# A change to a kernel

A Trainium2 kernel in raw Bass. Each change is traced through the code before it is run; then its result is given, and at the end why.

## The inputs

From the reference program:

~~~python
D_MODEL = 1024
BATCH = 1
SEQ = 256
DEPTH = 2
MEM_LEN = 256
N_BRANCHES = 4
MIX_WIDTH = D_MODEL // N_BRANCHES
HEAD_DIM = 64
MIX_HEADS = MIX_WIDTH // HEAD_DIM
NSA_CMP_LEN = 32
NSA_CMP_STRIDE = 16
NSA_SLC_LEN = 64
NSA_TOP_N = 8
NSA_WINDOW = 512
Q_BLOCK = 128
FORCE_BONUS = 1e4
N_BUCKETS = 32
MAX_DISTANCE = 128
RET_CHUNK = 128
ROPE_BASE = 10000.0
RET_NORM_EPS = 1e-5
RWKV_DECAY_LORA = 32
RWKV_AAA_LORA = 32
RWKV_GATE_LORA = 64
RWKV_GN_EPS = 64e-5
RWKV_SIZES = (MIX_WIDTH, MIX_WIDTH, MIX_WIDTH, RWKV_DECAY_LORA, RWKV_AAA_LORA, RWKV_GATE_LORA)
RWKV_COLS = sum(RWKV_SIZES)
CONV_WIDTH = 3
XA_HEADS = 4
XA_HEAD_DIM = D_MODEL // XA_HEADS
D_FF = 4 * D_MODEL
IN_SIZES = (MIX_WIDTH, 6 * HEAD_DIM, 3 * MIX_HEADS, 4 * MIX_WIDTH, RWKV_COLS, 3 * MIX_WIDTH, N_BRANCHES * D_MODEL)
IN_COLS = sum(IN_SIZES)
RMS_EPS = 1e-6
NEG_INF = -1e30
DEPTH_2 = 1
D_MIX = D_MODEL
SB_HEAD_DIM = 64
D_SB = D_MIX // 2
SB_HEADS = D_SB // SB_HEAD_DIM
BLOCK_Q = 128
LRU_BLOCKS = 4
def setup_inputs(seed=0):
    out = dict(first_inputs(seed))
    for name, value in second_inputs(seed + 1).items():
        if name != "x":
            out[name + "_2"] = value
    return out
def setup_inputs(seed=0):
    import zlib
    import numpy as np
    out = dict(_drawn_inputs(seed))
    spreads = {}
    factors = {'nsa_cmp_pe': 4.692,
     'ret_norm_g': 5.121,
     'rwkv_w2': 3.081,
     'rwkv_a0': 2.768,
     'rwkv_k_k': 5.525,
     'rwkv_k_a': 4.495,
     'rwkv_ln_g': 5.468,
     'rwkv_ln_b': 5.367,
     'ln_xa_pre': 2.763,
     'ln_xa_post': 2.814,
     'ln_mlp_pre': 2.766,
     'ln_mlp_post': 2.922,
     'q_norm_g_2': 8.0,
     'k_norm_g_2': 6.375,
     'lru_conv_b_2': 6.573,
     'lru_wa_2': 2.692,
     'lru_ba_2': 22.869,
     'lru_bx_2': 8.0,
     'conf_dw_b_2': 5.305,
     'conf_ln_g_2': 4.628,
     'conf_ln_b_2': 64.0,
     'conf_pw_b_2': 6.47,
     'norm2_g_2': 4.125}
    for name, (base, spread) in spreads.items():
        noise = np.random.default_rng([zlib.crc32(name.encode()), seed]).standard_normal(out[name].shape)
        drawn = base * np.exp(spread * noise) if base else spread * noise
        out[name] = jnp.asarray(drawn.astype(out[name].dtype))
    for name, factor in factors.items():
        out[name] = (out[name] * factor).astype(out[name].dtype)
    return out
~~~

## The kernel

This version passes the check below. Parts that the changes do not touch are left out, as marked.

~~~python
import collections
import itertools
import math
from contextlib import ExitStack
import numpy as np
import concourse.bass as bass
from concourse import mybir
F32 = mybir.dt.float32
FR = mybir.dt.float32r
ALU = mybir.AluOpType
ACT = mybir.ActivationFunctionType
AX = mybir.AxisListType
MUL, ADD, SUB, MAX = ALU.mult, ALU.add, ALU.subtract, ALU.max
# ... lines 14 to 36 left out
PAR2_COLS = Cols([("qg", 1), ("kg", 1), ("cw", 8), ("cb", 2),
                   ("wa", 256), ("wx", 256), ("ba", 2), ("bx", 2), ("lam", 2), ("db", 2),
                   ("lng", 2), ("lnb", 2), ("pw", 512), ("pb", 2), ("og", 8), ("rt", 288)])
GAINS = ("ln_mix_post", "ln_xa_post", "ln_mlp_post", "ln_mix_pre", "ln_mem", "ln_xa_pre", "ln_mlp_pre")
def shape_constants():
# ... lines 42 to 92 left out
    for nm, v in (("eps6", 1e-6), ("eps5", 1e-5), ("eps64", 64e-5), ("tiny", 1e-36)):
        put(nm, np.full((128, 1), v, np.float32))
# ... lines 95 to 140 left out
class Seq:
    def __init__(self, eng=None):
        self.e, self.seen = eng, {}
    def wait_ge(self, sem, value):
        if value > self.seen.get(sem.name, 0):
            self.seen[sem.name] = value
            if self.e is not None:
                self.e.wait_ge(sem, value)
    def matmul(self, o, a, b, start, stop, skip_group_check=False):
        return Nothing() if self.e is None else self.e.matmul(o, a, b, start=start, stop=stop,
                                                              skip_group_check=skip_group_check)
    def transpose(self, o, a, ident):
        return Nothing() if self.e is None else self.e.transpose(o, a, ident)
    def activation(self, o, a, f, bias=0.0, scale=1.0, accum_out=None):
        if self.e is None:
            return Nothing()
        if accum_out is None:
            return self.e.activation(o, a, f, bias=bias, scale=scale)
        return self.e.activation(o, a, f, bias=bias, scale=scale, accum_out=accum_out)
    def tensor_tensor(self, o, a, b, op):
        return Nothing() if self.e is None else self.e.tensor_tensor(o, a, b, op)
    def tensor_scalar(self, o, a, s1, s2, op0, op1=None):
        if self.e is None:
            return Nothing()
        if op1 is None:
            return self.e.tensor_scalar(o, a, s1, None, op0)
        return self.e.tensor_scalar(o, a, s1, s2, op0, op1)
    def scalar_tensor_tensor(self, o, a, s, b, op0, op1):
        return Nothing() if self.e is None else self.e.scalar_tensor_tensor(out=o, in0=a, scalar=s, in1=b,
                                                                            op0=op0, op1=op1)
    def tensor_tensor_scan(self, o, a, b, s, op0, op1):
        return Nothing() if self.e is None else self.e.tensor_tensor_scan(o, a, b, s, op0, op1)
    def tensor_copy(self, o, a):
        return Nothing() if self.e is None else self.e.tensor_copy(o, a)
    def tensor_reduce(self, o, a, op):
        return Nothing() if self.e is None else self.e.tensor_reduce(o, a, AX.X, op)
    def reciprocal(self, o, a):
        return Nothing() if self.e is None else self.e.reciprocal(o, a)
    def memset(self, o, v):
        return Nothing() if self.e is None else self.e.memset(o, v)
    def dma_start(self, o, a):
        return Nothing() if self.e is None else self.e.dma_start(o, a)
# ... lines 183 to 201 left out
        b, before = self.take(name)
# ... lines 203 to 210 left out
def build(nc, W, CW, CS, CO, PR, PR2, GB, x_in, mem_in, out, scratch, bias_d, gate_d):
    ctx = ExitStack()
    with ctx:
# ... lines 214 to 218 left out
        X = sb("resid", 2048)
# ... lines 220 to 235 left out
        psum = ctx.enter_context(nc.psum_tensor("psum", [128, 8, 512], F32))
        def sem(name):
            return ctx.enter_context(nc.semaphore(name))
        s_pe, s_act, s_dve, s_pool = sem("tensor_done"), sem("scalar_done"), sem("vector_done"), sem("pool_done")
# ... lines 240 to 245 left out
        P, A, V, G = Count(s_pe), Count(s_act), Count(s_dve), Count(s_pool)
        engines = (P, A, V, G)
        banks = collections.defaultdict(int)
# ... lines 249 to 264 left out
        Xv = X[:, :].rearrange("p (t d) -> p t d", t=2)
        hTv, axv = pair8(ht), pair8(ax)
# ... lines 267 to 269 left out
        def half(b, q=None):
            v = psum[:, b, :].rearrange("p (q n) -> p q n", q=2)
            return v if q is None else v[:, q, :]
# ... lines 273 to 278 left out
        def rows_of(e):
            return slice(64 * e, 64 * e + 64)
# ... lines 281 to 296 left out
        def norm_place():
            n = Place()
            n.junk, n.rs, n.xn = al(1024), al(8), al(2, 1024)
# ... lines 300 to 303 left out
        for l in range(2):
# ... lines 305 to 369 left out
            L.mem, L.junk, L.rs, L.tmp, L.rs2 = al(2, 1024), al(1024), al(8), al(1024), al(8)
            L.nxa = Place()
            L.nxa.junk, L.nxa.rs, L.nxa.xn = L.junk, L.rs2, L.mem
            L.nmem = L.nxa
            L.gb = al(1024)
# ... lines 375 to 380 left out
            L.rl, L.sq = al(2, 256), al(2, 256)
            L.gb2, L.rs3, L.tmp3 = al(1024), al(8), al(1024)
# ... lines 383 to 390 left out
        b2.rec = [al(2, 256) for _ in range(5)] + [al(2, 8), al(4)]
        b2.cnf = [al(2, 256), al(2, 256), al(1, 256)]
        b2.q = [b2.rec[3], b2.rec[4]]
        b2.sq, b2.rb = b2.rec[1], b2.rec[2]
# ... lines 395 to 407 left out
        mo.n2.junk = al(1024)
        mo.n2.rs = al(8)
# ... lines 410 to 463 left out
        def tensor(pe, branch):
# ... lines 465 to 497 left out
            def proj(rhs, *name):
# ... lines 499 to 501 left out
                for q in range(n):
                    cs = slice(128 * q, 128 * q + 128)
# ... lines 504 to 507 left out
            def proj_rows(rhs, *name):
# ... lines 509 to 511 left out
                for t in range(2):
                    ts = slice(128 * t, 128 * t + 128)
# ... lines 514 to 532 left out
            def tok_out(lhs, *name, between=None, ready=None):
# ... lines 534 to 536 left out
                def part(u, j, i, t, ks=range(4)):
                    ts = slice(128 * t, 128 * t + 128)
# ... lines 539 to 561 left out
            def rows_part(rhs, i, *name):
                u, wh, wl = unit()
                for t in range(2):
                    if i == 0:
                        bank(*name, t, keep=True)
                    ts = slice(128 * t, 128 * t + 128)
# ... lines 568 to 576 left out
            def filler(l):
                todo = fill_list()
                def fill(n=1):
                    for _ in range(n):
                        what = todo.pop(0)
                        if what[0] == "v":
                            proj_rows(hTv, *what, l)
                        else:
                            proj(hTv, *what, l)
                return fill
            pe.wait_ge(s_const, 16)
            for l in range(2):
# ... lines 589 to 596 left out
                if l == 0:
                    warm(4)
                    pe.wait_ge(s_dve, V["mix", l])
                    proj(hTv, "kcks", l)
# ... lines 601 to 606 left out
                if l:
                    pe.wait_ge(s_dve, V["mix", l])
                    proj(hTv, "kcks", l)
                proj(hTv, "q", l)
                proj(hTv, "kw", l)
                if l == 0:
                    warm(4)
                proj_rows(hTv, "vg", l)
# ... lines 615 to 677 left out
                for nm, rws in (("w2", slice(0, 32)), ("a2", slice(32, 64)), ("g2", slice(64, 128))):
# ... lines 679 to 691 left out
                for j in range(2):
                    two = [bank("att", 2 * j + e, l) for e in range(2)]
                    pe.wait_ge(s_dve, V["rk", l])
                    for c, o in ((0, slice(0, 256)), (128, slice(256, 384))):
# ... lines 696 to 720 left out
                def within(n):
                    two = pair("M", n, l)
                    for i, (nm, c) in enumerate(M_PAIRS[n]):
                        lt = L.bP if nm[1] == "b" else L.kP
                        rt = L.aP if nm[0] == "a" else L.rP
                        cs = slice(128 * c, 128 * c + 128)
                        for j in range(2):
                            o = slice(256 * i + 128 * j, 256 * i + 128 * j + 128)
                            for e in range(2):
                                es = rows_of(e)
                                ins = mm(psum[:, two[e], o], [(lt[es, j, cs], rt[es, j, cs])])
# ... lines 732 to 812 left out
                for j in range(2):
                    js = slice(128 * j, 128 * j + 128)
                    ins = mm(psum[:, b, js], [(L.tm["b"][:, 0, js], L.Ub[:, js]), (L.tm["k"][:, 0, js], L.tm["v"][:, 0, js])])
# ... lines 816 to 830 left out
                for m in BRANCHES:
                    u, wh, wl = unit()
                    for jj in range(4):
                        b = bank("merge", m, jj, l)
                        pe.wait_ge(s_dve, V["oT", m, l])
                        for q in range(2):
                            cs = slice(256 * jj + 128 * q, 256 * jj + 128 * q + 128)
# ... lines 838 to 842 left out
                tok_out(hTv, "mixout", l, between=lambda: norm(L.mem, "mem", l), ready=("merged", l))
# ... lines 844 to 850 left out
                for g in range(4):
                    proj(hTv, "qx", g, l)
# ... lines 853 to 881 left out
                tok_out(hTv, "xout", l, ready=("ox", l))
                norm(L.nxa.xn, "mlp", l, idle=12)
                P.mark("mlp start", l)
                pe.wait_ge(s_dve, V["mlp", l])
                acc = {(t, j): bank("mlpout", l, t, j, keep=True) for t in range(2) for j in range(2)}
                def up(g):
                    for i in (0, 2):
                        proj(hTv, "up", g, i, l)
                def down(g):
                    two = {}
                    for t, j in ((0, 0), (0, 1), (1, 0), (1, 1)) if g == 7 else ((0, 0), (1, 0), (0, 1), (1, 1)):
# ... lines 893 to 896 left out
                        ts = slice(128 * t, 128 * t + 128)
# ... lines 898 to 900 left out
                        ins.then_inc(s_pe, P("mlpout", l, t, j))
# ... lines 902 to 922 left out
            def scores(hg):
# ... lines 924 to 926 left out
                for c, o in ((0, slice(0, 256)), (128, slice(256, 384))):
# ... lines 928 to 970 left out
            for i in (0, 2):
                proj(hTv, "bq", i)
                if i:
                    keys_var(0)
                proj(hTv, "bk", i)
                pe.wait_ge(s_dve, V["qsq", i])
                stats(b2.sq, "qvar", i)
            proj(hTv, "cvl")
            keys_var(2)
            proj(hTv, "cgt")
            rows_part(hTv, 0, "vv")
            scores(0)
            scores(1)
            rows_part(hTv, 1, "vv")
            scores(2)
            proj(hTv, "zx")
            sums(0)
            sums(1)
            proj(hTv, "xg")
            taps(0)
            pe.wait_ge(s_dve, V["xr"])
            for nm in ("wa", "wx"):
                b = bank(nm)
                for j in range(2):
                    ins = mm(half(b, j), [(R(nm)[:, 128 * j:128 * j + 128], b2.rec[0][:, j, :])])
# ... lines 996 to 1006 left out
            group_norm(1, 2, b2.rec[3])
# ... lines 1008 to 1031 left out
            rt = R("rt").rearrange("p (k n) -> p k n", k=8)
            b = bank("logits")
            for t in range(2):
                pe.wait_ge(s_act, A["hf", t])
                pe.wait_ge(s_dve, V["hf", t])
                ins = mm(psum[:, b, 64 * t:64 * t + 36], [(mo.hf[:, k, 128 * t:128 * t + 128], rt[:, k, :]) for k in range(8)])
# ... lines 1038 to 1049 left out
            def few():
# ... lines 1051 to 1101 left out
                def scatter(e):
                    pe.wait_ge(s_act, A["SE", e])
                    pe.wait_ge(s_act, A["YE", e])
                    for t in range(2):
                        for j in range(2):
                            js = slice(64 * j, 64 * j + 64)
                            ins = pe.matmul(psum[:, 2 * t + j, :], mo.SE[e % 3][js, t, :], mo.YE[e % 2][js, :], e == 0, e == 31)
# ... lines 1109 to 1144 left out
            def many():
                def expert_in(e):
                    four = [weights() for _ in range(4)]
                    for n, nm in enumerate(("dg", "du")):
                        for i in (0, 2):
                            b = bank(nm, e, i)
                            for q in range(2):
                                cs = slice(128 * (i + q), 128 * (i + q) + 128)
# ... lines 1153 to 1157 left out
                def expert_out(e):
                    for j in range(2):
                        u, w = weights()
                        for t in range(2):
                            ts = slice(128 * t, 128 * t + 128)
# ... lines 1163 to 1174 left out
        def scalar(ac, branch):
            now = {"unit": 0, "split": 0}
            def act(o, a, f, *name, bias=0.0, scale=1.0, acc=None, after=True):
                if after:
                    ac.wait_ge(s_act, A.n)
                ac.activation(o, a, f, bias, scale, acc).then_inc(s_act, A(*name))
            def copy(o, a, *name):
                act(o, a, ACT.Copy, *name)
            def gone(*name):
                freed[name] = (A, A.n)
            def unit():
                u = now["unit"]
                now["unit"] = u + 1
                while now["split"] <= min(u + LOOK, n_units - 1):
                    upper()
            def upper():
                v = now["split"]
                now["split"] = v + 1
                if whole(v):
                    return
                ac.wait_ge(s_w[slot_at[v]], landed[v])
                if before(v) >= 0:
                    ac.wait_ge(s_pe, P["unit", before(v)])
                act(parts(v)[0], raw(v), ACT.Copy, "hi", v, after=False)
            def norm(src, n, t, *name, after=None):
                for j in range(2):
                    if after:
                        ac.wait_ge(s_dve, V[(*after, "x", t, j)])
                    act(n.junk[:, 512 * j:512 * j + 512], src[:, t, 512 * j:512 * j + 512], ACT.Square, *name, "sq", t, j,
                        acc=n.rs[:, 2 * t + j:2 * t + j + 1], after=False)
                ac.wait_ge(s_dve, V[(*name, "ms", t)])
                act(n.rs[:, 6 + t:7 + t], n.rs[:, 2 * t + 1:2 * t + 2], ACT.Sqrt, *name, "rt", t, bias=n.rs[:, 4 + t:5 + t],
                    scale=1.0 / 1024)
            def norm_cut(dst, t, *name):
                for j in range(2):
# ... lines 1210 to 1219 stand in the diff
                    scale=1.0 / 1024)
            def root(o, eps, scale, *name):
                ac.wait_ge(s_pe, P[name])
                act(o, half(banks[name]), ACT.Sqrt, *name, bias=C(eps), scale=scale)
                gone(*name)
            def inverse_root(o, eps, scale, *name):
                ac.wait_ge(s_pe, P[name])
                act(o, half(banks[name]), ACT.Ln, *name, "log", bias=C(eps), scale=scale, after=False)
                gone(*name)
                act(o, o, ACT.Exp, *name, scale=-0.5)
            ac.dma_start(Xv, x_in.rearrange("b (t p) d -> p (b t) d", t=2)).then_inc(s_x, 16)
            ac.dma_start(cst[:, :], CS).then_inc(s_const, 16)
            ac.dma_start(par[:, :], PR).then_inc(s_par, 16)
            ac.dma_start(arena[:, 0:896], CO[:, 0:896]).then_inc(s_once, 16)
            ac.wait_ge(s_x, 16)
            for l in range(2):
                L = layers[l]
                if l == 0:
                    for t in range(2):
                        norm(Xv, L.nmix, t, "mix", l)
                    upper()
                    ac.wait_ge(s_const, 16)
                    ac.wait_ge(s_par, 16)
                    ac.wait_ge(s_once, 16)
                    ac.wait_ge(s_pe, P["rowb"])
                    copy(m0.rowb[0:4, :], psum[0:4, banks["rowb",], :], "rowb")
                    gone("rowb")
                    for t in range(2):
                        norm_cut(hTv, t, "mix", l)
                    for _ in range(LOOK):
                        upper()
                    ac.wait_ge(s_bias, 16)
# ... lines 1252 to 1348 left out
                for nm, dst, o in (("w2", L.lw, 0), ("a2", L.aa, 2), ("g2", L.gg, None)):
                    ac.wait_ge(s_pe, P[nm, l])
                    if o is None:
                        copy(dst, half(banks[nm, l]), nm, l)
                    else:
                        for j in range(2):
                            act(dst[:, j, :], half(banks[nm, l], j), ACT.Tanh, nm, l, scale=0.5, bias=L.hb[:, o + j:o + j + 1])
# ... lines 1356 to 1393 left out
                def take(dst, *name):
                    ac.wait_ge(s_pe, P[(*name, l)])
                    v = psum[:, banks[(*name, l)], 0:256]
                    copy(dst, v if name[0] != "y" else v.rearrange("p (a n) -> p a n", a=2), *name, l)
                    gone(*name, l)
                take(L.Rb, "R", 0)
                fill()
                take(L.Ub, "Ub", 0)
                fill()
                take(L.yT[:, :, 0:128], "y", 0)
                fill()
                take(L.Rb, "R", 1)
                fill()
                take(L.Ub, "Ub", 1)
                fill()
                take(L.yT[:, :, 128:256], "y", 1)
                fill()
                fill()
                unit()
                ac.wait_ge(s_dve, V["ysq", l])
                inverse_root(L.yrb, "eps64", 1.0 / 64, "yvar", l)
                ac.wait_ge(s_dve, V["yout", l])
                copy(oT[2][0], L.t1, "oT2", l)
                ac.wait_ge(s_pe, P["mix end", l])
                for m in range(3):
                    unit()
                for jj in range(4):
                    js = slice(2 * jj, 2 * jj + 2)
                    ac.wait_ge(s_dve, V["sum", jj, l])
                    act(hTv[0][:, js, :], L.Gt[:, 8 * BRANCHES[0] + 2 * jj:8 * BRANCHES[0] + 2 * jj + 2, :], ACT.Copy, "merged", jj, l,
                        scale=0.5)
                unit()
                unit()
                ac.wait_ge(s_mem, 16 * (l + 1))
                for t in range(2):
                    norm(L.mem, L.nmem, t, "mem", l)
# ... lines 1430 to 1439 stand in the diff
                    copy(L.kx[:, 2 * g:2 * g + 2, :], half(banks["kx", g, l]), "kx", g, l)
                    gone("kx", g, l)
                ac.wait_ge(s_dve, V["merged", 3, l])
                norm(Xv, L.nxa, 1, "xa", l, after=("mixout", l))
                for g in range(KEYS):
                    keys(g)
                for t in range(2):
                    norm_cut(hTv, t, "xa", l)
                for g in range(KEYS, 4):
                    keys(g)
                for g in range(4):
                    unit()
                    ac.wait_ge(s_pe, P["qx", g, l])
                    copy(L.qx[:, 2 * g:2 * g + 2, :], half(banks["qx", g, l]), "qx", g, l)
                    gone("qx", g, l)
                for t in range(2):
                    for hp in range(2):
                        i = 4 * t + 2 * hp
                        ac.wait_ge(s_dve, V["sxmax", t, hp, l])
                        for e in range(2):
                            act(L.pr[:, i + e, :], half(banks["sx", t, hp, l], e), ACT.Exp, "sxexp", l, bias=L.f[:, i + e, 1:2],
                                scale=1.0 / 16, acc=L.f[:, i + e, 2:3])
                        gone("sx", t, hp, l)
                def values(j):
                    for t in range(2):
                        key = ("vx", j, l, t)
                        ac.wait_ge(s_pe, P[key])
                        copy(L.vx[:, t, 512 * j:512 * j + 512], psum[:, banks[key], :], *key)
                        gone(*key)
                unit()
                unit()
                values(0)
                unit()
                for mc in range(2):
                    for h in range(4):
                        key = ("pxT", mc, h, l)
                        ac.wait_ge(s_pe, P[key])
                        copy(L.pxT[:, 4 * mc + h, :], psum[:, banks[key], 0:256], *key)
                        gone(*key)
                unit()
                values(1)
                for h in range(4):
                    ac.wait_ge(s_pe, P["ox", h, l])
# ... lines 1483 to 1491 stand in the diff
                unit()
                ac.wait_ge(s_pe, P["mlp start", l])
                ac.wait_ge(s_dve, V["mlp", l])
                def up(g):
                    for i in (0, 2):
                        unit()
                        ac.wait_ge(s_pe, P["up", g, i, l])
                        if g or i:
                            ac.wait_ge(s_dve, V["hh", g if i else g - 1, 0 if i else 2, l])
                        act(L.rl, half(banks["up", g, i, l]), ACT.Relu, "up", g, i, l)
                        gone("up", g, i, l)
                        ac.wait_ge(s_dve, V["sq", g, i, l])
                        if g >= 2:
                            ac.wait_ge(s_pe, P["down", g - 2, l])
                        copy(hh[g % 2][0][:, i:i + 2, :], L.sq, "hh", g, i, l)
                up(0)
                for g in range(8):
                    if g < 7:
                        up(g + 1)
                        unit()
# ... lines 1512 to 1520 stand in the diff
                unit()
            ac.wait_ge(s_pe, P["b2 start"])
            ac.wait_ge(s_dve, V["b2 start"])
            ac.wait_ge(s_par2, 16)
            xr, t1, t2, t3, aL, sm, hbv = b2.rec
            cu, ct1, ct2 = b2.cnf
            def keeps(hg):
                zs, sp_ = b2.st[hg % 3]
                ac.wait_ge(s_dve, V["zs", hg])
                act(sp_, zs, ACT.Abs, "abs", hg)
                act(sp_, sp_, ACT.Exp, "keep exp", hg, scale=-1.0)
                act(sp_, sp_, ACT.Ln, "keep", hg, bias=C("ones")[:, 0:1])
            def weights(hg):
                wt = b2.st[hg % 3][0]
                ac.wait_ge(s_dve, V["logw", hg])
                act(wt, wt, ACT.Exp, "wts", hg)
            def take_ya(hg):
                ac.wait_ge(s_pe, P["ya", hg])
                copy(b2.yc[0][:, hg, :], psum[:, banks["ya", hg], 0:256], "ya", hg)
                gone("ya", hg)
            def group_root(i, n, rn):
                ac.wait_ge(s_pe, P["gn", i])
                ac.wait_ge(s_dve, V["gnsq", i])
                act(rn[:, 0, :], psum[:, banks["gn", i], 0:256], ACT.Sqrt, "gn", i, bias=C("eps6"), scale=1.0 / (128 * n))
                gone("gn", i)
            def group_cut(i, n):
                q = (0, 4, 6)[i]
                ac.wait_ge(s_dve, V["gnout", i])
                copy(axv[0][:, q:q + n, :], b2.yc[i], "ynorm", i)
            def keys_root(i):
                ac.wait_ge(s_pe, P["kvar", i])
                act(flat(b2.rk[:, i // 2]), psum[:, banks["kvar", i], 0:8], ACT.Sqrt, "rk", i, bias=C("eps6"), scale=1.0 / 64)
# ... lines 1553 to 1598 left out
            for nm, dst, o in (("wa", t1, 0), ("wx", t2, 2)):
                ac.wait_ge(s_pe, P[nm])
                for j in range(2):
                    act(dst[:, j, :], half(banks[nm,], j), ACT.Tanh, nm, scale=0.5, bias=hbv[:, o + j:o + j + 1])
# ... lines 1603 to 1636 left out
            for t in range(2):
                norm(Xv, mo.n2, t, "n2", after=("bout",))
# ... lines 1639 to 1650 left out
            def store(*name):
                ac.wait_ge(s_dve, V[name])
                ac.dma_start(out.rearrange("b (t p) d -> p (b t) d", t=2), Xv).then_inc(s_out, 16)
                ac.wait_ge(s_out, 16)
            def few():
# ... lines 1656 to 1684 left out
                for t in range(2):
                    ac.wait_ge(s_dve, V["few", t])
                    ac.dma_start(out[0, 128 * t:128 * t + 128, :], Xv[:, t, :]).then_inc(s_out, 16)
# ... lines 1688 to 1697 left out
        def vector(ve, branch):
            now = {"unit": 0, "split": 0}
            def tt(o, a, b, op, *name, after=True):
                if after:
                    ve.wait_ge(s_dve, V.n)
                ve.tensor_tensor(o, a, b, op).then_inc(s_dve, V(*name))
            def ts(o, a, s1, s2, op0, op1, *name, after=True):
                if after:
                    ve.wait_ge(s_dve, V.n)
                ve.tensor_scalar(o, a, s1, s2, op0, op1).then_inc(s_dve, V(*name))
            def stt(o, a, s, b, op0, op1, *name, after=True):
                if after:
                    ve.wait_ge(s_dve, V.n)
                ve.scalar_tensor_tensor(o, a, s, b, op0, op1).then_inc(s_dve, V(*name))
            def copy(o, a, *name):
                ve.wait_ge(s_dve, V.n)
                ve.tensor_copy(o, a).then_inc(s_dve, V(*name))
# ... lines 1715 to 1717 left out
            def rec(o, a, *name):
                ve.wait_ge(s_dve, V.n)
                ve.reciprocal(o, a).then_inc(s_dve, V(*name))
            def mset(o, v, *name):
                ve.wait_ge(s_dve, V.n)
                ve.memset(o, v).then_inc(s_dve, V(*name))
            def scan(o, a, b, *name):
                ve.wait_ge(s_dve, V.n)
                ve.tensor_tensor_scan(o, a, b, 0.0, MUL, ADD).then_inc(s_dve, V(*name))
            def gone(*name):
                freed[name] = (V, V.n)
            def lower(dst, src, *name):
                tt(dst[1], src, dst[0].bitcast(F32), SUB, *name)
            def unit():
                u = now["unit"]
                now["unit"] = u + 1
                while now["split"] <= min(u + LOOK, n_units - 1):
                    lower_part()
            def lower_part():
                v = now["split"]
                now["split"] = v + 1
                if whole(v):
                    return
                hi, lo = parts(v)
                ve.wait_ge(s_act, A["hi", v])
                tt(lo, raw(v), hi.bitcast(F32), SUB, "lo", v, after=False)
            def norm(src, n, t, *name):
                ve.wait_ge(s_act, A[(*name, "sq", t, 0)])
                ts(n.rs[:, 4 + t:5 + t], n.rs[:, 2 * t:2 * t + 1], 1.0 / 1024, 1e-6, MUL, ADD, *name, "ms", t)
                ve.wait_ge(s_act, A[(*name, "rt", t)])
                rec(n.rs[:, 6 + t:7 + t], n.rs[:, 6 + t:7 + t])
                ve.wait_ge(s_gain, 16 * (gain_of["".join(map(str, name))] + 1))
                for j in range(2):
# ... lines 1751 to 1776 stand in the diff
            for l in range(2):
                L = layers[l]
                if l == 0:
                    for t in range(2):
                        norm(Xv, L.nmix, t, "mix", l)
                    lower_part()
                    ve.wait_ge(s_const, 16)
                    ve.wait_ge(s_par, 16)
                    ve.wait_ge(s_once, 16)
                    for t in range(2):
                        norm_cut(hTv, t, "mix", l)
                    for _ in range(LOOK):
                        lower_part()
                    for h in range(4):
                        ve.wait_ge(s_pe, P["bias", h])
                        tt(m0.bm[:, h, :], psum[:, banks["bias", h], 0:384], m0.causal, ADD, "bias")
                        gone("bias", h)
                    ve.wait_ge(s_bias, 16)
                V.mark("norm end", l)
                ve.wait_ge(s_pe, P["norm end", l])
                todo = fill_list()
                def fill(n=1):
                    for _ in range(n):
                        kind, *i = todo.pop(0)
                        unit()
                        if kind == "g":
                            ve.wait_ge(s_act, A["g", l])
                            stt(L.gs, L.gth, 1.0, half(banks["g", l]), ADD, MUL, "gs", l)
                            gone("g", l)
                        elif kind == "u":
                            mset(L.u[:, :, 0:2], 0.0)
                            ve.wait_ge(s_pe, P["u", l])
# ... lines 1809 to 1817 left out
                for e in range(2):
                    es = slice(64 * e, 64 * e + 64)
# ... lines 1820 to 1829 left out
                def scores(br):
                    for t in range(2):
# ... lines 1832 to 1836 left out
                        for hp in range(2):
                            hs = slice(2 * hp, 2 * hp + 2)
                            ve.wait_ge(s_hank, 48 + 16 * l)
                            stt(Sp[:, hs, :], across(two)[:, :, 256 * hp:256 * hp + nk], 0.125, L.bm[:, hs, mo_:mo_ + nk],
# ... lines 1841 to 1846 left out
                def shares(br):
                    for t in range(2):
                        Sp, f = L.S[br, t]
                        ve.wait_ge(s_act, A["sexp", br, t, l])
                        rec(f[:, :, 3:4], f[:, :, 2:3])
# ... lines 1852 to 1865 left out
                for e in range(2):
                    stt(by_row(Sv)[:, e], psum[:, two[e], 0:128].rearrange("p (a n) -> p a n", n=32)[:, :, 0:15], 0.125,
# ... lines 1868 to 1874 left out
                rec(st[:, :, 1:2], st[:, :, 1:2])
                for t in range(2):
                    ts4 = slice(4 * t, 4 * t + 4)
                    stt(st[:, ts4, 1:2], gtv[:, t, :, 0:1], C("rowf")[:, t:t + 1], st[:, ts4, 1:2], MUL, MUL)
# ... lines 1879 to 1884 left out
                for i in (6, 2, 3, 0, 1, 4, 5):
                    stt(L.zf[:, i, :], L.zf[:, i, :], R(f"mu{l}")[:, i:i + 1], L.zr[:, i, 1:257], MUL, ADD, "zf", l)
# ... lines 1887 to 1926 left out
                stt(L.k2, L.t1, 1.0, L.k, ADD, MUL)
# ... lines 1928 to 1932 left out
                stt(L.kk, L.t2, 1e12, L.kk, ALU.min, MUL)
# ... lines 1934 to 1945 left out
                stt(L.rcen, half(banks["rmean", l]), -1.0 / 64, L.ro, MUL, ADD)
# ... lines 1947 to 1955 left out
                stt(L.aP.rearrange(f4, c=2), L.kk.rearrange(f4, c=2), -1.0, L.Eq, MUL, MUL, "aP", l)
# ... lines 1957 to 1995 left out
                for i in range(1, 7):
# ... lines 1997 to 2010 left out
                    if i == 2:
                        cv, xt = R(f"conv{l}"), L.conv
                        for j in range(2):
                            ts(xt[:, j, :], L.u[:, j, 0:256], cv[:, j:j + 1], None, MUL, None)
                            for k in (1, 2):
                                stt(xt[:, j, :], L.u[:, j, k:k + 256], cv[:, 2 * k + j:2 * k + j + 1], xt[:, j, :], MUL, ADD)
# ... lines 2017 to 2022 left out
                for j in range(2):
                    stt(L.Ms[:, j, :], psum[:, banks["Ms", l], 128 * j:128 * j + 128], L.midv[:, j, 0, 4:5], C("bones"), MUL, MUL)
# ... lines 2025 to 2029 left out
                stt(L.t1, half(banks["ymean", l]), -1.0 / 64, L.yT, MUL, ADD)
# ... lines 2031 to 2033 left out
                def merge(m, jj):
# ... lines 2035 to 2037 left out
                    stt(gsl, gsl, 1.0, half(banks["merge", m, jj, l]), ADD, MUL, "merge", m, jj, l, after=False)
# ... lines 2039 to 2061 left out
                def low(jj):
                    js = slice(2 * jj, 2 * jj + 2)
                    ve.wait_ge(s_act, A["merged", jj, l])
                    stt(hTv[1][:, js, :], first[:, js, :], 0.5, hTv[0][:, js, :].bitcast(F32), MUL, SUB, "merged", jj, l, after=False)
                for jj in range(4):
                    js = slice(2 * jj, 2 * jj + 2)
                    merge(BRANCHES[3], jj)
                    ve.wait_ge(s_pool, G["sum", BRANCHES[2], jj, l])
                    tt(first[:, js, :], first[:, js, :], L.Gt[:, 8 * BRANCHES[3] + 2 * jj:8 * BRANCHES[3] + 2 * jj + 2, :], ADD,
# ... lines 2071 to 2077 left out
                    norm(L.mem, L.nmem, t, "mem", l)
                for t in range(2):
                    norm_cut(axv, t, "mem", l)
                unit()
                post(L.gb, 3 * l + 1, L.rs, L.tmp, 0, "mixout", l)
                norm(Xv, L.nxa, 0, "xa", l)
                unit()
                post(L.gb, 3 * l + 1, L.rs, L.tmp, 1, "mixout", l)
                norm(Xv, L.nxa, 1, "xa", l)
                for g in range(KEYS):
                    unit()
                for t in range(2):
                    norm_cut(hTv, t, "xa", l)
                for g in range(KEYS, 8):
                    unit()
                for t in range(2):
                    for hp in range(2):
                        i = 4 * t + 2 * hp
                        ve.wait_ge(s_pe, P["sx", t, hp, l])
                        red(L.f[:, i:i + 2, 0:1], half(banks["sx", t, hp, l]), MAX)
                        ts(L.f[:, i:i + 2, 1:2], L.f[:, i:i + 2, 0:1], -1.0 / 16, None, MUL, None, "sxmax", t, hp, l)
                unit()
                ve.wait_ge(s_act, A["sxexp", l])
                rec(L.f[:, :, 3:4], L.f[:, :, 2:3])
                tt(L.pr, L.pr, wide(L.f[:, :, 3:4], 256), MUL, "px", l)
                for g in range(1, 4):
                    unit()
                for h in range(4):
                    ve.wait_ge(s_act, A["ox", h, l])
                    lower(tuple(x[:, 2 * h:2 * h + 2, :] for x in hTv), half(banks["ox", h, l]), "ox", h, l)
                    gone("ox", h, l)
                for _ in range(3):
                    unit()
# ... lines 2111 to 2118 stand in the diff
                def up(g):
                    for i in (0, 2):
                        unit()
                        ve.wait_ge(s_act, A["up", g, i, l])
                        tt(L.sq, L.rl, L.rl, MUL, "sq", g, i, l)
                        ve.wait_ge(s_act, A["hh", g, i, l])
                        lower(tuple(x[:, i:i + 2, :] for x in hh[g % 2]), L.sq, "hh", g, i, l)
                up(0)
                for g in range(8):
                    if g < 7:
                        up(g + 1)
                        unit()
                        unit()
                unit()
                n, name = (layers[1].nmix, ("mix", 1)) if l == 0 else (b2.n1, ("n1",))
# ... lines 2134 to 2141 stand in the diff
            ve.wait_ge(s_pe, P["b2 start"])
            ve.wait_ge(s_par2, 16)
            xr, t1, t2, t3, aL, sm, hbv = b2.rec
            cu, ct1, ct2 = b2.cnf
            lam = R("lam").unsqueeze(2)
            def logits(hg):
                zs = b2.st[hg % 3][0]
                if hg >= 3:
                    ve.wait_ge(s_pe, P["ya", hg - 3])
                ve.wait_ge(s_pe, P["z", hg])
                for e in range(2):
                    b = banks["z", hg, e]
                    for t, c0, c1 in ((0, 0, 256), (1, 256, 384)):
                        c = 2 * (hg % 2) + e
                        stt(zs[:, e, c0:c1], psum[:, b, c0:c1], b2.rk[:, hg // 2, t, c:c + 1], b2.never[:, c0:c1], MUL, ADD,
                            "zs", hg)
                    gone("z", hg, e)
            def log_keep(hg):
                zs, lk = b2.st[hg % 3]
                ve.wait_ge(s_act, A["keep", hg])
                stt(lk, zs, 0.0, lk, MAX, ADD, "lk", hg)
            def log_weight(hg):
                zs = b2.st[hg % 3][0]
                for e in range(2):
                    ve.wait_ge(s_pe, P["cum", hg, e])
                    tt(zs[:, e, :], zs[:, e, :], psum[:, banks["cum", hg, e], 0:384], SUB)
                    gone("cum", hg, e)
                ts(zs, zs, 0.0, None, ALU.min, None, "logw", hg)
            def group_norm(i, n, rn):
                ve.wait_ge(s_act, A["gn", i])
                rec(rn[:, 0, :], rn[:, 0, :])
                q = (0, 4, 6)[i]
                for j in range(n):
                    stt(b2.yc[i][:, j, :], b2.yc[i][:, j, :], R("og")[:, q + j:q + j + 1], rn[:, 0, :], MUL, MUL, "gnout", i)
# ... lines 2176 to 2182 left out
            stt(b2.qg[:, 0:1], R("qg"), 0.125, R("kg"), MUL, MUL)
# ... lines 2184 to 2187 left out
            stt(sm[:, :, 0:1], lam, -1.0, lam, MUL, ALU.min, "sm0")
            for i in (0, 2):
                unit()
                ve.wait_ge(s_act, A["bq", i])
                tt(b2.sq, b2.q[i // 2], b2.q[i // 2], MUL, "qsq", i)
# ... lines 2193 to 2198 left out
                rec(b2.rb, b2.rb)
                stt(b2.zq[:, i:i + 2, :], b2.q[i // 2], b2.qg[:, 0:1], b2.rb, MUL, MUL, "zq", i // 2)
            unit()
            ve.wait_ge(s_act, A["rk", 2])
            rec(b2.rk, b2.rk)
            unit()
            ve.wait_ge(s_act, A["cgt"])
            stt(b2.zu[:, :, 30:286], ct1, 1.0, cu, ADD, MUL)
# ... lines 2207 to 2216 left out
            for j in range(2):
                ts(xr[:, j, :], b2.zx[:, j, 0:256], R("cw")[:, j:j + 1], R("cb")[:, j:j + 1], MUL, ADD)
                for k in range(1, 4):
                    stt(xr[:, j, :], b2.zx[:, j, k:k + 256], R("cw")[:, 2 * k + j:2 * k + j + 1], xr[:, j, :], MUL, ADD, "xr")
# ... lines 2221 to 2228 left out
            rec(sm[:, :, 3:4], sm[:, :, 3:4])
            tt(sm[:, :, 4:5], sm[:, :, 4:5], sm[:, :, 3:4], MUL)
            tt(sm[:, :, 2:3], sm[:, :, 2:3], sm[:, :, 4:5], ADD)
            stt(sm[:, :, 5:6], lam, 0.0, sm[:, :, 2:3], ALU.min, SUB)
# ... lines 2233 to 2237 left out
            stt(t2, t2, 1.0, xr, ADD, MUL)
# ... lines 2239 to 2241 left out
            stt(t1, t1, 1.0, t3, ADD, MUL, "uvar")
# ... lines 2243 to 2247 left out
            stt(t2, t2, 0.5, t1, MUL, MUL)
# ... lines 2249 to 2251 left out
            stt(t3, t3, 1.0, b2.xg, ADD, MUL)
            stt(b2.yc[1], t3, 0.5, xr, MUL, MUL)
# ... lines 2254 to 2260 left out
            stt(cu, psum[:, banks["cmean",], 0:256].unsqueeze(1).broadcast_to([128, 2, 256]), -1.0 / 256, cu, MUL, ADD)
# ... lines 2262 to 2267 left out
            rec(ct2[:, 0, :], ct2[:, 0, :])
# ... lines 2269 to 2273 left out
            stt(ct1, ct1, 1.0, cu, ADD, MUL)
# ... lines 2275 to 2286 left out
            for t in range(2):
                for j in range(2):
                    js = slice(512 * j, 512 * j + 512)
                    ve.wait_ge(s_pe, P["bout", t, j])
                    tt(Xv[:, t, js], Xv[:, t, js], psum[:, banks["bout", t, j], :], ADD, "bout", "x", t, j, after=False)
                    gone("bout", t, j)
                norm(Xv, mo.n2, t, "n2")
# ... lines 2294 to 2314 left out
            stt(l3, oh1, -2e30, l3, MUL, ADD)
# ... lines 2316 to 2321 left out
            rec(col(1), col(1))
            ve.wait_ge(s_act, A["fine"])
            ts(col(5), col(4), 1.0, None, ADD, None)
            rec(col(5), col(5))
            stt(col(5), col(5), 0.5, col(1), MUL, MUL)
# ... lines 2327 to 2338 left out
            def few():
# ... lines 2340 to 2351 left out
                stt(mo.gp[:, :, :, 1], gw, 2.0, mo.gp[:, :, :, 0].bitcast(F32), MUL, SUB, "gp")
# ... lines 2353 to 2360 left out
                for t in range(2):
                    ve.wait_ge(s_pe, P["moe", t])
                    for j in range(2):
                        js = slice(512 * j, 512 * j + 512)
                        tt(Xv[:, t, js], Xv[:, t, js], psum[:, 2 * t + j, :], ADD, "few", t, after=False)
            def many():
                def expert_in(e):
                    for i in (0, 2):
                        ve.wait_ge(s_act, A["dg", e, i])
                        stt(mo.dsg[:, i:i + 2, :], mo.dsg[:, i:i + 2, :], 1.0, half(banks["dg", e, i]), ADD, MUL)
# ... lines 2371 to 2376 left out
                def expert_out(e):
                    for j in range(2):
                        for t in range(2):
                            xs = Xv[:, t, 512 * j:512 * j + 512]
                            ve.wait_ge(s_pe, P["dd", e, j, t])
                            stt(xs, psum[:, banks["dd", e, j, t], :], gw[:, t, e:e + 1], xs, MUL, ADD, "many")
# ... lines 2383 to 2389 left out
        def pool(gp, branch):
# ... lines 2391 to 2393 left out
            def post(dst, i):
                gp.dma_start(dst[:, 0:1024], GB[i:i + 1, :].broadcast_to([128, 1024])).then_inc(s_post, 16)
# ... lines 2396 to 2413 left out
            for l in range(2):
# ... lines 2415 to 2441 left out
                for m in BRANCHES[1:3]:
                    for jj in range(4):
                        js = slice(2 * jj, 2 * jj + 2)
                        gp.wait_ge(s_dve, V["merge", m, jj, l])
                        gp.wait_ge(s_pool, G.n)
                        gp.tensor_tensor(first[:, js, :], first[:, js, :], L.Gt[:, 8 * m + 2 * jj:8 * m + 2 * jj + 2, :],
# ... lines 2448 to 2450 left out
                post(L.gb, 7 * l)
                gp.wait_ge(s_dve, V["xa", l, "xn", 1, 1])
                gain(f"mlp{l}")
                gp.wait_ge(s_dve, V["mixout", l, "x", 1, 1])
                post(L.gb, 7 * l + 1)
                gp.wait_ge(s_dve, V["mlp", l, "xn", 1, 1])
                gain("mix1" if l == 0 else "n1")
                gp.wait_ge(s_pe, P["mlp start", l])
                gp.wait_ge(s_act, A["mlp", l, "hi", 1, 1])
                gp.wait_ge(s_dve, V["mlp", l])
                if l:
                    gp.dma_start(par2, PR2).then_inc(s_par2, 16)
                post(L.gb2, 7 * l + 2)
# ... lines 2464 to 2470 left out
        def sync(sp, branch):
            def load(u):
# ... lines 2473 to 2475 left out
                if had is not None and whole(had):
                    sp.wait_ge(s_pe, P["unit", had])
                elif had is not None:
# ... lines 2479 to 2501 left out
        def fork(q, counts, few, many, states):
# ... lines 2503 to 2515 left out
            if q.e is None:
# ... lines 2517 to 2552 left out
def pack_params(i):
# ... lines 2554 to 2589 left out
    rt = np.concatenate([i["router_coarse_2"][0], i["router_fine_2"][0]], 1)
    put("rt", rt.reshape(8, 128, 36).transpose(1, 0, 2))
    return c1, c2
def pack_weights(i):
# ... lines 2594 to 2602 left out
    def halves(w, n):
# ... lines 2604 to 2606 left out
    for l in range(2):
# ... lines 2608 to 2616 left out
        halves(i["xa_wkv"][l][:, :1024], 2)
        halves(i["xa_wq"][l], 2)
# ... lines 2619 to 2621 left out
        halves(w1, 1)
        for g in range(8):
            if g < 7:
                halves(w1[:, 512 * g + 512:], 1)
# ... lines 2626 to 2670 left out
~~~

## The check

Each version is built for the chip and then run in the instruction-level simulator with its race detector on. The run must end, and the outputs must be finite and agree with the reference within bounds. A version can fail by a data race, a semaphore race, a deadlock, NaN or inf, wrong values, a read of memory that it has not written, or a refusal by the build. The simulator fills memory that was never written with NaN and refuses most reads of bytes that still belong to an earlier tile.

## Change 1, to the kernel above

~~~diff
--- before.py
+++ after.py
@@ -1210,10 +1210,10 @@
                     ac.wait_ge(s_pe, P[(*name, t, j)])
                     act(dst[0][:, 4 * j:4 * j + 4, 128 * t:128 * t + 128], heads4(banks[(*name, t, j)]), ACT.Copy,
                         *name, "hi", t, j, after=False)
-            def post(rs, tmp, t, *name):
+            def post(rs, junk, t, *name):
                 for j in range(2):
                     ac.wait_ge(s_pe, P[(*name, t, j)])
-                    act(tmp[:, 512 * j:512 * j + 512], psum[:, banks[(*name, t, j)], :], ACT.Square, *name, "sq", t, j,
+                    act(junk[:, 512 * j:512 * j + 512], psum[:, banks[(*name, t, j)], :], ACT.Square, *name, "sq", t, j,
                         acc=rs[:, 2 * t + j:2 * t + j + 1])
                 ac.wait_ge(s_dve, V[(*name, "ms", t)])
                 act(rs[:, 6 + t:7 + t], rs[:, 2 * t + 1:2 * t + 2], ACT.Sqrt, *name, "rt", t, bias=rs[:, 4 + t:5 + t],
@@ -1430,10 +1430,10 @@
                 for t in range(2):
                     norm_cut(axv, t, "mem", l)
                 unit()
-                post(L.rs, L.tmp, 0, "mixout", l)
+                post(L.rs, L.junk, 0, "mixout", l)
                 norm(Xv, L.nxa, 0, "xa", l, after=("mixout", l))
                 unit()
-                post(L.rs, L.tmp, 1, "mixout", l)
+                post(L.rs, L.junk, 1, "mixout", l)
                 def keys(g):
                     unit()
                     ac.wait_ge(s_pe, P["kx", g, l])
@@ -1483,9 +1483,9 @@
                     copy(hTv[0][:, 2 * h:2 * h + 2, :], half(banks["ox", h, l]), "ox", h, l)
                 for _ in range(3):
                     unit()
-                post(L.rs, L.tmp, 0, "xout", l)
+                post(L.rs, L.junk, 0, "xout", l)
                 norm(Xv, L.nxa, 0, "mlp", l, after=("xout", l))
-                post(L.rs, L.tmp, 1, "xout", l)
+                post(L.rs, L.junk, 1, "xout", l)
                 norm_cut(hTv, 0, "mlp", l)
                 norm(Xv, L.nxa, 1, "mlp", l, after=("xout", l))
                 norm_cut(hTv, 1, "mlp", l)
@@ -1512,9 +1512,9 @@
                         unit()
                 unit()
                 n, name = (layers[1].nmix, ("mix", 1)) if l == 0 else (b2.n1, ("n1",))
-                post(L.rs3, L.tmp3, 0, "mlpout", l)
+                post(L.rs3, n.junk, 0, "mlpout", l)
                 norm(Xv, n, 0, *name, after=("mlpout", l))
-                post(L.rs3, L.tmp3, 1, "mlpout", l)
+                post(L.rs3, n.junk, 1, "mlpout", l)
                 norm_cut(hTv, 0, *name)
                 norm(Xv, n, 1, *name, after=("mlpout", l))
                 norm_cut(hTv, 1, *name)
@@ -1751,26 +1751,27 @@
                     js = slice(512 * j, 512 * j + 512)
                     stt(n.xn[:, t, js], src[:, t, js], n.rs[:, 6 + t:7 + t], gn[:, js], MUL, MUL, *name, "xn", t, j,
                         after=j == 0)
-            def norm_cut(dst, t, *name, full=None):
-                for j in range(2):
+            def norm_cut(dst, t, *name, halves=(0, 1)):
+                for j in halves:
                     sl = (slice(None), slice(4 * j, 4 * j + 4), slice(128 * t, 128 * t + 128))
                     pv = heads4(banks[(*name, t, j)])
                     ve.wait_ge(s_act, A[(*name, "hi", t, j)])
-                    if full is not None:
-                        copy(full[sl], pv)
                     tt(dst[1][sl], pv, dst[0][sl].bitcast(F32), SUB, *name, after=False)
                     gone(*name, t, j)
             def post(gb, n, rs, tmp, t, *name):
-                ve.wait_ge(s_act, A[(*name, "sq", t, 0)])
-                ts(rs[:, 4 + t:5 + t], rs[:, 2 * t:2 * t + 1], 1.0 / 1024, 1e-6, MUL, ADD, *name, "ms", t)
-                ve.wait_ge(s_act, A[(*name, "rt", t)])
-                rec(rs[:, 6 + t:7 + t], rs[:, 6 + t:7 + t])
                 ve.wait_ge(s_post, 16 * n)
                 for j in range(2):
                     js = slice(512 * j, 512 * j + 512)
-                    stt(tmp[:, js], psum[:, banks[(*name, t, j)], :], rs[:, 6 + t:7 + t], gb[:, js], MUL, MUL)
+                    ve.wait_ge(s_act, A[(*name, "sq", t, j)])
+                    tt(tmp[:, js], psum[:, banks[(*name, t, j)], :], gb[:, js], MUL, after=j == 0)
+                    if j == 0:
+                        ts(rs[:, 4 + t:5 + t], rs[:, 2 * t:2 * t + 1], 1.0 / 1024, 1e-6, MUL, ADD, *name, "ms", t)
+                ve.wait_ge(s_act, A[(*name, "rt", t)])
+                rec(rs[:, 6 + t:7 + t], rs[:, 6 + t:7 + t])
+                for j in range(2):
+                    js = slice(512 * j, 512 * j + 512)
+                    stt(Xv[:, t, js], tmp[:, js], rs[:, 6 + t:7 + t], Xv[:, t, js], MUL, ADD, *name, "x", t, j, after=j == 0)
                     gone(*name, t, j)
-                    tt(Xv[:, t, js], Xv[:, t, js], tmp[:, js], ADD, *name, "x", t, j)
             def wide(ap, n):
                 return ap.broadcast_to([128, ap.shape[1], n])
             ve.wait_ge(s_x, 16)
@@ -2111,8 +2112,9 @@
                 post(L.gb, 3 * l + 2, L.rs, L.tmp, 0, "xout", l)
                 norm(Xv, L.nxa, 0, "mlp", l)
                 post(L.gb, 3 * l + 2, L.rs, L.tmp, 1, "xout", l)
-                norm_cut(hTv, 0, "mlp", l)
+                norm_cut(hTv, 0, "mlp", l, halves=(0,))
                 norm(Xv, L.nxa, 1, "mlp", l)
+                norm_cut(hTv, 0, "mlp", l, halves=(1,))
                 norm_cut(hTv, 1, "mlp", l)
                 unit()
                 ve.wait_ge(s_pe, P["mlp start", l])
@@ -2134,8 +2136,9 @@
                 post(L.gb2, 3 * l + 3, L.rs3, L.tmp3, 0, "mlpout", l)
                 norm(Xv, n, 0, *name)
                 post(L.gb2, 3 * l + 3, L.rs3, L.tmp3, 1, "mlpout", l)
-                norm_cut(hTv, 0, *name)
+                norm_cut(hTv, 0, *name, halves=(0,))
                 norm(Xv, n, 1, *name)
+                norm_cut(hTv, 0, *name, halves=(1,))
                 norm_cut(hTv, 1, *name)
                 unit()
             V.mark("b2 start")
~~~

### Trace

**Step 1. Hunks in order.**
- Scalar `post`: parameter renamed; the squares' discard output goes to `junk`.
- Scalar mixout and xout: `L.tmp` becomes `L.junk`. Scalar mlpout: `L.tmp3` becomes `n.junk`, with `n` being `layers[1].nmix` or `b2.n1`.
- Vector `norm_cut`: `full` is dropped, `halves` is added.
- Vector `post`: `s_post` is waited first; `tmp = psum * gb` per half after `A[sq,t,j]`; `ms` between the halves; then `rt`, `rec`, and `Xv = tmp * rs + Xv`; `gone` moves after it.
- Vector mlp and mlpout: the second half of `norm_cut` for t=0 moves behind `norm` for t=1.

**Step 2. Does the scalar engine overwrite its own junk unordered?** `norm` issues its squares with `after=False`. In `post`, both squares use the default `after=True`, and the closing Sqrt also waits on `ac.wait_ge(s_act, A.n)`. Both squares have therefore completed before any following `norm` writes `L.junk`. In the other direction, `norm` ends in a Sqrt with the same wait, and the next `post` square waits again. For mixout, the earlier mem norm used `L.nxa.junk = L.junk` and closed the same way. No square overlaps another on these bytes.

**Step 3. Is `n.junk` free when mlpout starts?** The old first write to it was `norm(Xv, n, 0, ...)`, after V x 0 0. The new first write follows `P["mlpout", l, 0, 0]`. The order in `down(7)` is (0,0),(0,1),(1,0),(1,1).
- `hh`: the old write was ordered only after mlpout 0 1, because `rt` 0 follows square 0 1. The PE could still be reading `hh[1]` for t=1, so an overlap with `hh` would already have raced.
- `L.rl`, `L.sq`: the last reader of `L.rl` is the vector `tt(L.sq, L.rl, L.rl, ...)`, that of `L.sq` the vector `lower(..., "hh", 7, 2, l)` behind it. Group 7's product needs that half of `hh`, so mlpout 0 0 comes after it. The exact wait in `down` is left out, but the passing values require it.
- `L.gb2`, `L.rs3`: both were live through t=1 while old `norm` 0 wrote the junk, so they are disjoint.
- `L.tmp3`: the old timing alone would permit an aligned overlap. Suppose one exists. Scalar writes half j, vector writes tmp half j only after `A[sq,t,j]`, and the scalar norm square of half j waits V x t j, the last read. For t=1, scalar squares come after V x 0 0 and x 0 1. Even an exact overlap is ordered.

The allocation lines themselves are partly left out.

**Step 4. Vector `post`, mixout t=0.** `tt(tmp[0:512])` has `after=True` and reads bank (0,0) after `A[sq,0,0]`. Scalar may be reading bank (0,1) then. These are `banks[(*name, t, j)]`, each a full 512-column bank, so the Trainium skill's PSUM page, which flags two engines in one bank and quadrant, finds no collision. Vector touches bank (0,1) only after `A[sq,0,1]`. Each bank's scalar reader has finished.

`ts(... "ms")` reads `rs[:,0]`, the accumulator of square 0, already complete. `tt(tmp[512:1024])` has `after=False`: its bytes were last read by earlier vector instructions, and the j=0 `tt` already waited for `V.n` beyond that. `rec` waits for `V.n`, so both halves of tmp are complete. `stt` j=0 waits for `rec`; j=1 needs only `rec` and tmp, both covered. The Vector page warns that same-engine read-after-write needs a semaphore, and every such pair here has one.

**Step 5. First toucher of tmp.** Previously the scalar wrote it after the P wait. Vector now writes it after `A[sq,t,0]`, which follows that same P wait, so ordering against an earlier occupant is inherited. Every tmp element is written before `stt` reads it. For t=1, `tt` j=0 waits for all of t=0's and `norm`'s vector work.

**Step 6. `rs` columns.** The scalar xout Sqrt rewrites `rs[:, 6+t]`, last read by the mixout `stt` x t 1. Scalar `norm` waited for V `("mixout", l, "x", t, 1)`. That closes it.

**Step 7. Can the early `s_post` wait lock up?** The pool's xout load waits for V xa xn 1 1, then mixout x 1 1, both earlier on the vector queue than xout `post`. Its mlpout load waits for `V["mlp", l]`, `P["mlp start", l]`, and `A["mlp", l, "hi", 1, 1]`, all before vector reaches mlpout. The mixout load stands after the merge loop; lines 2448 to 2450 are left out and may hold a wait, but nothing printed there depends on mixout statistics. Scalar needs `ms`, vector needs square 0 before it and square 1 before its second product; scalar issues square 1 without waiting for `ms`. There is no cycle.

**Step 8. Buffer overwrite of gb.** Pool reloads `L.gb` after mixout x 1 1. The gb readers now precede `rec`, hence precede that mark. Ordered.

**Step 9. Split `norm_cut`.** Vector order is cut (0,0), norm 1, cut (0,1), cut 1. Scalar order is post 1, cut 0 both halves, norm 1. Vector norm 1 waits for scalar square 1 0, behind scalar cut 0, which needs PE transposes of t=0. Those need V xn 0 and banks freed by earlier work. The xout or mlpout banks are all released in `post` 1, ahead of cut (0,0). Bank ("mlp",0,1) is released later, and norm 1 on vector waits for no t=1 transpose, so a PE stall on that bank ends. `V["mlp", l]` still takes its last value from cut 1, so readers of `hTv[1]` wait for every half. Its `after=False` writes are disjoint slices.

**Step 10. Dropped `full`.** No printed call passes it. The router buffer `mo.hf` is awaited through both `A["hf", t]` and `V["hf", t]`, names that `norm_cut` would not record from its inner unnamed `copy`. A leftover `full=` caller in omitted lines looks unlikely, but cannot be excluded.

**Step 11. Operands and values.** `tensor_tensor` takes one PSUM and one SBUF fp32 input; `stt` takes SBUF operands and a `[128,1]` scalar at partition 0. Both are legal. `(y*g)*r + X` equals the former `(y*r)*g + X` up to rounding. Names `sq,t,j` exist on A for both j. `gone` comes later than the last PSUM read, so it is only conservative.

**Step 12. Weighing.** No fault was found. The riskiest new access is the mlpout square into `n.junk` before the residual update; it is closed by `ac.wait_ge(s_pe, P[(*name, t, j)])` together with the `hh` dependence of step 3. Remaining doubt lies in omitted allocations, pool lines and any unseen `full` caller. The forecast is a pass.

Verdict before the run: it passes the check (chance of passing: 88 in 100).

### Result

The version passed the check. It also gave the right result on a Trainium2 chip.

## Why change 1 passed

A near version failed with a data race:

~~~text
PsumBankConflict: PSUM bank conflict (core 0): DVE READ(psum) and the earlier Activation READ(psum) both use PSUM bank 4, partitions 0-31, and nothing orders them: the earlier instruction is Activation instruction #179 and engine DVE is only synchronized with Activation instructions through #178.
Prior Instruction I-1688 : ACT Activation wait:S[scalar_done]>=174 out=[dt.float32@arena_set+14336:[[17632, 128], [1, 512]], dt.float32@arena_set+15360:[[17632, 128], [1, 1]]] in=[dt.float32@psum_set+2048:[[4096, 128], [1, 512]], 0, 1, 0] func=ActivationFunctionType.Square  update:S[scalar_done]++1
[cut]
~~~

From that version to this one:

~~~diff
--- before.py
+++ after.py
@@ -1763,8 +1763,7 @@
                 for j in range(2):
                     js = slice(512 * j, 512 * j + 512)
-                    ve.wait_ge(s_pe, P[(*name, t, j)])
+                    ve.wait_ge(s_act, A[(*name, "sq", t, j)])
                     tt(tmp[:, js], psum[:, banks[(*name, t, j)], :], gb[:, js], MUL, after=j == 0)
                     if j == 0:
-                        ve.wait_ge(s_act, A[(*name, "sq", t, 0)])
                         ts(rs[:, 4 + t:5 + t], rs[:, 2 * t:2 * t + 1], 1.0 / 1024, 1e-6, MUL, ADD, *name, "ms", t)
                 ve.wait_ge(s_act, A[(*name, "rt", t)])
~~~

The risk is that VectorE now multiplies the projection's PSUM bank by the gain before the root is known, while ScalarE squares the same bank. Previously VectorE first read it after `A[(*name, "rt", t)]`, and each ScalarE square was complete by then. This version waits per half with `ve.wait_ge(s_act, A[(*name, "sq", t, j)])` before `tt(tmp[:, js], psum[...], ...)`, so ScalarE has finished each bank before VectorE opens it. While VectorE reads half 0, ScalarE may read half 1, which lies in another bank.

The near version waited only for `P[(*name, t, j)]`, which orders VectorE behind the matmul and not behind the other reader. Its message names DVE READ and Activation READ on bank 4, with DVE synchronized only through #178 while #179 is a Square. That square's accumulator output at 15360 lies 1024 past its output at 14336, which fits `L.junk` followed by `L.rs`, column 0. The pair is therefore likely half 0 of t=0 in a mixout or xout `post`. Half 1 had the same hole: the near version had by then waited only for square 0.

The rule comes from the message and the PSUM page: two engines on one bank and quadrant collide, reads against reads included. The hazard is thus real on trn2; the near version on a chip is not run.

The trace in hindsight. Step 4 decided it: "Vector touches bank (0,1) only after `A[sq,0,1]`. Each bank's scalar reader has finished." The near version lacked that wait on both halves; its reported pair is likely half 0, for which step 4 names the wait on `A[sq,0,0]`.

Step 9 has false words: "The xout or mlpout banks are all released in `post` 1". The t=0 banks are released by `gone(*name, t, j)` in `post` for t=0, and only the two t=1 banks in the other; its conclusion stands.

Step 12 ranks the square into `n.junk` as the riskiest access; the near run points to the PSUM product of step 4 instead.

Steps 3, 7 and 10 rested partly on left-out allocations, the `down` wait, pool lines and unseen `full` callers. The pass settles those doubts for the checked run.

To carry over. When a PSUM read is moved ahead of a statistic that another engine computes from the same bank, check that it waits for that engine's read of that very bank, half by half; a wait for the matmul alone does not order two readers.
